# A change to a kernel

A Trainium2 kernel in raw Bass. Each change is traced through the code before it is run; then its result is given, and at the end why.

## The inputs

From the reference program:

~~~python
D_MODEL = 2048
BATCH = 1
SEQ = 256
DEPTH = 1
SSM_WIDTH = D_MODEL // 2
SSM_GROUP = 16
SSM_GROUPS = SSM_WIDTH // SSM_GROUP
SSM_STATE = 64
DT_MIN = 0.001
DT_MAX = 0.1
ATTN_HEADS = 8
HEAD_DIM = 128
ATTN_WIDTH = ATTN_HEADS * HEAD_DIM
MOBA_BLOCK = 256
MOBA_TOPK = 3
Q_BLOCK = 128
REL_BUCKETS = 32
REL_MAX_DIST = 128
D_FF = 4 * D_MODEL
N_MOD = 6
EPS = 1e-6
NEG_INF = -1e30
IN_WIDTH = SSM_WIDTH + 3 * ATTN_WIDTH + 2 * D_MODEL
D_RNN = 2048
N_RNN_BLOCKS = 8
RNN_BLOCK = D_RNN // N_RNN_BLOCKS
CONV_WIDTH = 4
LRU_C = 8.0
N_Q_HEADS = 32
N_KV_HEADS = 4
HEAD_DIM_2 = 64
Q_GROUP = N_Q_HEADS // N_KV_HEADS
WINDOW = 128
ATTN_BLOCK = 128
ROPE_THETA = 10000.0
D_FF_2 = 4 * D_MODEL
RMS_EPS = 1e-6
NEG_INF_2 = -1e30
IN_SPLITS = (D_RNN, D_RNN, N_Q_HEADS * HEAD_DIM_2, N_KV_HEADS * HEAD_DIM_2, N_KV_HEADS * HEAD_DIM_2, D_MODEL, D_MODEL)
IN_OFFSETS = tuple(int(o) for o in np.cumsum(IN_SPLITS)[:-1])
D_IN = int(sum(IN_SPLITS))
_drawn_inputs = setup_inputs
def setup_inputs(seed=0):
    out = dict(first_inputs(seed))
    for name, value in second_inputs(seed + 1).items():
        if name != "x":
            out[name + "_2"] = value
    return out
def setup_inputs(seed=0):
    import zlib
    import numpy as np
    out = dict(_drawn_inputs(seed))
    spreads = {}
    factors = {'rel_bias': 2.681,
     'norm_mix_g': 8.0,
     'ssm_a_re': 64.0,
     'ssm_a_im': 64.0,
     'ssm_log_dt': 64.0,
     'ssm_b_re': 64.0,
     'ssm_b_im': 64.0,
     'ssm_c_re': 64.0,
     'ssm_c_im': 64.0,
     'b_glu': 35.349,
     'norm_mlp_g': 5.078,
     'b_rg_a_2': 61.472,
     'b_rg_x_2': 8.0,
     'attn_sinks_2': 4.004,
     'conv_b_2': 3.519}
    for name, (base, spread) in spreads.items():
        noise = np.random.default_rng([zlib.crc32(name.encode()), seed]).standard_normal(out[name].shape)
        drawn = base * np.exp(spread * noise) if base else spread * noise
        out[name] = __import__('jax').numpy.asarray(drawn.astype(out[name].dtype))
    for name, factor in factors.items():
        out[name] = (out[name] * factor).astype(out[name].dtype)
    return out
~~~

## The kernel

This version passes the check below. Parts that the changes do not touch are left out, as marked.

~~~python
from contextlib import ExitStack
import math
import numpy as np
import concourse.bass as bass
from concourse import mybir
from concourse.alu_op_type import AluOpType as ALU
F32 = mybir.dt.float32
F32R = mybir.dt.float32r
I32 = mybir.dt.int32
ACT = mybir.ActivationFunctionType
AX = mybir.AxisListType.X
P = 128
T = 256
# ... lines 14 to 16 left out
SPN = 4
LOOK = 3
NW = 984
# ... lines 20 to 24 left out
EARLY = {46: (0,), 49: (1,), 52: (2,), 55: (3,), 59: (4,), 63: (5, 6, 7)}
TAKEN = {49: 0, 52: 1, 55: 2, 58: 3, 61: 4}
NEARLY = 8
NWIDE = 56
SSM0 = 11
STRIDE = 7
MAGIC = 12582912.0
TWO_PI = 2.0 * math.pi
GELU_C = 0.7978845608028654
GELU_A = 0.044715
def two_pi_parts():
    c1 = np.float32(6.28125)
# ... lines 37 to 80 left out
        self.sem = sem
# ... lines 82 to 84 left out
class Operand:
    def __init__(self, R, *blocks):
        self.R, self.blocks = R, blocks
    def hi(self, k, n=1):
        o = self.blocks[k // 8] * 4096 + (k % 8) * T
        return self.R[:, o:o + n * T]
# ... lines 91 to 101 stand in the diff
        return self.ids[-1]
def phase_tick(p):
    return SSM0 + p + p // STRIDE
# ... lines 105 to 107 left out
def woven(ticks, main, side):
    going = []
    for n in ticks:
        main(n)
        going += side(n)
        going = [g for g in going if next(g, "end") != "end"]
# ... lines 114 to 119 left out
def program(nc, ctx, I, out, scr_x, scr_b):
    def sb(name, shape, dt=F32):
        return ctx.enter_context(nc.sbuf_tensor(name, shape, dt))
    def sem(name):
        return ctx.enter_context(nc.semaphore(name))
    pe, act, vec, pool, sp = nc.tensor, nc.scalar, nc.vector, nc.gpsimd, nc.sync
    raw = sb("raw", [P, RAWN, 1024])
    whi = sb("whi", [P, SPN, 1024], F32R)
    wlo = sb("wlo", [P, SPN, 1024], F32R)
    R = sb("R", [P, 16384], F32R)
# ... lines 130 to 140 left out
    PS = ctx.enter_context(nc.psum_tensor("PS", [P, 8, 512], F32))
# ... lines 142 to 174 left out
    dt_, th_, a_, b_, c_, d_, g_ = (pv(i) for i in range(5, 12))
# ... lines 176 to 182 left out
    cos128, sin128, z_turn, z_first = dt_, th_, a_[:, 0:2], a_[:, 2:4]
# ... lines 184 to 200 left out
    g3 = lambda v, k=4: v.rearrange("p (k n) -> p k n", k=k)
    nb = lambda v, k=4: v.unsqueeze(1).broadcast_to([P, k, T])
    h, yg, ys, ya, mg, h2, hid = (Operand(R, *b) for b in ((0, 1), (2,), (0,), (3,), (1, 2), (0, 3), (1, 2)))
    HU, H, xc, YA, MG, H2, HID = (Operand(R, *b) for b in ((0, 3), (1, 2), (0, 3), (0, 3), (1, 2), (0, 3), (1, 2)))
# ... lines 205 to 211 left out
    vt, at, gt_ = Tally(), Tally(), Tally()
# ... lines 213 to 217 left out
    p_once = Points(sem("p_once"), "c", "cols", "bias", "stat2", "stat3", "stat3b", "stat4", "stat4b")
    x_turned, x_copied, sq_done, sq_used = sem("x_turned"), sem("x_copied"), sem("sq_done"), sem("sq_used")
    c_masked, b_made, m_turned, m_copied = sem("c_masked"), sem("b_made"), sem("m_turned"), sem("m_copied")
# ... lines 221 to 228 stand in the diff
    gelu_v, gelu_a, yg_ready = sem("gelu_v"), sem("gelu_a"), sem("yg_ready")
    bh_done, bh_copied, v_turned, v_copied = sem("bh_done"), sem("bh_copied"), sem("v_turned"), sem("v_copied")
# ... lines 231 to 237 left out
    hid_sq, hid_hi, hid_ready = sem("hid_sq"), sem("hid_hi"), sem("hid_ready")
# ... lines 239 to 250 left out
    panels, unit_src, panel_of = [], [], []
    def panel(name, i, W, k0, nkt, c0, operand, ready, freed, by_token=False):
        v = W.rearrange("(k p) n -> p k n", p=P)
        x = Panel(name, i, len(unit_src), nkt // 2, 2, operand, ready, freed, by_token)
        for u in range(nkt // 2):
            unit_src.append(v[:, k0 + 2 * u:k0 + 2 * u + 2, c0:c0 + 512])
            panel_of.append(x)
        panels.append(x)
        return x
    def rg_panel(name, p, W, freed):
        v = W.rearrange("o b (k p) j -> p (o b k) j", p=P)
        x = Panel(name, p, len(unit_src), 1, 4, xc, lambda k: (xc_ready, k // 4 + 1), freed)
        unit_src.append(v[:, 4 * p:4 * p + 4, :])
        panel_of.append(x)
        panels.append(x)
    w_in, w_in2 = w2("w_in"), w2("w_in_2")
    by_h = lambda k: (h_ready, k + 1)
    for i in range(2):
        panel("u", i, w_in, 0, 16, i * 512, h, by_h, (evac_a["u"], i + 1))
    turns = [0, 1, 2, 3, 8, 9, 10, 11, 4, 5, 6, 7, 12, 13, 14, 15]
    unit_src, panel_of = [unit_src[n] for n in turns], [panel_of[n] for n in turns]
    for x in panels:
        x.ids = [n for n in range(16) if panel_of[n] is x]
    for name, c0 in (("ga", 4096), ("gb", 6144)):
        for i in range(4):
            panel(name, i, w_in, 0, 16, c0 + i * 512, h, by_h, (evac_a[name], i + 1))
    for i in range(2):
        for name, c0 in (("q", 1024), ("k", 2048), ("v", 3072)):
            panel(name, i, w_in, 0, 16, c0 + i * 512, h, by_h, (evac_a[name], i + 1))
    for i in range(2):
        panel("glu", i, w2("w_glu"), 0, 8, i * 512, yg, lambda k: (yg_ready, k + 1), (ys_ready, i + 1))
    for i in range(4):
        panel("ps", i, w2("w_proj_ssm"), 0, 8, i * 512, ys, lambda k: (ys_ready, k // 4 + 1), (evac_v["ps"], i + 1))
    for i in range(4):
        panel("pa", i, w2("w_proj_attn"), 0, 8, i * 512, ya, lambda k: (ya_ready, k + 1), (evac_v["pa"], i + 1))
    for i in range(4):
        panel("w_out", i, w2("w_out"), 0, 16, i * 512, mg, lambda k: (mg_ready, k // 4 + 1), (evac_v["res1"], i + 1))
    def ffn(W1, W2, src, ready, hidden, c0, name2, freed2):
# ... lines 289 to 295 stand in the diff
    ffn(w2("w_ff1"), w2("w_ff2"), h2, lambda k: (h2_ready, k + 1), hid, 0, "ff2", evac_v["res2"])
    for i in range(4):
        panel("conv", i, w_in2, 0, 16, i * 512, H if i > 1 else HU,
              (lambda k: (H_ready, k + 1)) if i > 1 else (lambda k: (hu_ready, k + 1)), (evac_v["conv"], i + 1))
    by_H = lambda k: (H_ready, k + 1)
    for i in range(4):
        rg_panel("rg_a", i, I["w_rg_a_2"], (ra_a, 3 * i + 1))
        panel("Q", i, w_in2, 0, 16, 4096 + i * 512, H, by_H, (q_a, i + 1))
        rg_panel("rg_x", i, I["w_rg_x_2"], (rx_a, i + 1))
        panel("yr", i, w_in2, 0, 16, 2048 + i * 512, H, by_H, (yr_a, 3 * i + 1))
    panel("KV", 0, w_in2, 0, 16, 6144, H, by_H, (q_a, 6))
    for i in range(4):
        panel("gr", i, w_in2, 0, 16, 6656 + i * 512, H, by_H, (evac_a["gr"], i + 1))
    for i in range(4):
        panel("rp", i, w2("w_rnn_proj_2"), 0, 16, i * 512, xc, lambda k: (yr_ready, k // 4 + 1), (evac_v["rp"], i + 1))
    for i in range(4):
        panel("gt", i, w_in2, 0, 16, 8704 + i * 512, H, by_H, (evac_a["gt"], i + 1))
    for i in range(4):
        panel("ap", i, w2("w_attn_proj_2"), 0, 16, i * 512, YA, lambda k: (YA_ready, k // 4 + 1), (evac_v["ap"], i + 1))
    for i in range(4):
        panel("wo2", i, w2("w_out_2"), 0, 16, i * 512, MG, lambda k: (mg_ready, 4 + k // 4 + 1), (evac_a["wo"], i + 1))
    ffn(w2("w_mlp_up_2"), w2("w_mlp_down_2"), H2, lambda k: (H2_ready, k + 1), HID, 16, "o", evac_v["o"])
    assert len(unit_src) == NW
    end_of = {(x.name, x.i): x.last for x in panels}
# ... lines 320 to 326 stand in the diff
    units = []
    acc_groups = [(1, 0), (1, 1), (2, 0), (2, 1), (3, 0), (3, 1), (4, 0), (4, 1), (5, 0), (5, 1)]
    def ada_src(g, q, kt):
# ... lines 330 to 353 left out
    def prepared(n):
# ... lines 355 to 360 left out
        first = at_unit[min(n - 1 + LOOK, NW - 1)] + 1
        return range(first, at_unit[min(n + LOOK, NW - 1)] + 1)
# ... lines 363 to 385 left out
    def sync_program():
        for j, (kind, n, nk, src) in enumerate(units):
            if before(j) is not None:
                sp.wait_ge(*consumed(before(j)))
            sp.dma_start(words(j).rearrange("p (k n) -> p k n", k=nk), src).then_inc(raw_in[slot(j)], 16)
# ... lines 391 to 393 left out
                sp.dma_start(out[0, i * P:(i + 1) * P, q * 512:q * 512 + 512], Xt[:, i, q * 512:q * 512 + 512]).then_inc(out_saved, 16)
        sp.wait_ge(out_saved, 128)
        sp.wait_ge(x_saved, 16)
# ... lines 397 to 403 stand in the diff
        def condition():
            pe.wait_ge(c_in, 32)
            pe.transpose(PS[:, 6, 0:16], S0[0:16, :], ident[0:16, 0:16]).then_inc(p_once.sem, 1)
# ... lines 407 to 415 left out
        def x_turn():
# ... lines 417 to 419 left out
            for f2 in range(8):
                bank = 4 + f2 % 3
                if f2 >= 3:
                    pe.wait_ge(x_copied, f2 - 2)
                for i in range(2):
                    for j in range(2):
                        kt = 2 * f2 + j
                        t = pe.transpose(PS[:, bank, j * T + i * P:j * T + i * P + P], xn[:, i, kt * P:(kt + 1) * P], ident[:, :])
                t.then_inc(x_turned, 1)
                free[bank] = (x_copied, f2 + 1)
                if f2 % 2:
                    yield
        def stats(point, src, made, read, bank=4):
            pe.wait_ge(*made)
            pe.wait_ge(*v_once.at("ones"))
            wait_bank(bank)
            pe.matmul(PS[:, bank, 0:T], ones[:, :], src, start=True, stop=True).then_inc(p_once.sem, 1)
            free[bank] = read
        def stats_by_tile(point, ahead, first, read):
# ... lines 439 to 442 left out
            for m in range(4):
                pe.wait_ge(last_sq, first + m + 1)
# ... lines 445 to 470 left out
        def row_close(q):
            bank = row_close_bank[q]
            pe.wait_ge(row_copied, q + 1)
            if q:
                wait_bank(bank)
                wait_bank(bank + 1)
# ... lines 477 to 485 left out
        def acc_close(g, bank):
            a = fv(U + 1024 * g, 1024) if g < 2 else aacc[:, :]
            pe.wait_ge(acc_done, 16 * g + 16)
            wait_bank(bank)
# ... lines 490 to 521 left out
        def ssm():
            pe.wait_ge(m_copied, 8)
            for i in range(36):
                if i < 32:
                    ft, j = i // 4, i % 4
                    if i % 16 == 0:
                        pe.wait_ge(evac_a["u"], i // 16 + 1)
# ... lines 529 to 555 left out
        def turn_v(g):
            pe.wait_ge(evac_a["v"], g + 1)
# ... lines 558 to 564 left out
        def head(hd):
            w, ba = awv[:, hd % 3, :], 4 + hd % 3
            pt = w[:, 384:768]
            pe.wait_ge(evac_a["k"], hd // 4 + 1)
# ... lines 569 to 583 left out
            pe.matmul(PS[:, ba, 128:256], vn[:, 1, vh], pt[:, 256:384], start=False, stop=True,
                      skip_group_check=True).then_inc(av_done, 1)
# ... lines 586 to 592 left out
        def swap_halves(i, n, dst):
            pe.wait_ge(rope_in, 64)
            pe.wait_ge(q_a, i + 1)
            for m in range(n):
                bank = 4 + m // 2
                wait_bank(bank)
# ... lines 599 to 611 left out
        def pair(pr):
# ... lines 613 to 627 left out
            for x in range(2):
                o = x * 384
                for src, dst in ((256, 0), (0, 128), (128, 256)):
                    t = pe.transpose(PS[:, ba[x], dst:dst + P], s_[:, o + src:o + src + P], ident[:, :])
# ... lines 632 to 636 left out
            for x in range(2):
                hs = slice(64 * x, 64 * x + 64)
                o = x * 384
                pe.matmul(PS[hs, ba[0], 0:256], fv(VN + kv * 64, 64), pt[:, o:o + 256], start=True, stop=False, skip_group_check=True)
                t = pe.matmul(PS[hs, ba[0], 128:256], fv(VN + 256 + kv * 64, 64), pt[:, o + 256:o + 384], start=False, stop=True,
                              skip_group_check=True)
            t.then_inc(o2_done, 1)
            free[ba[0]] = free[ba[1]] = (o2_copied, pr + 1)
            yield
        def stats4b():
            pe.wait_ge(n_sum, SQ_END)
            wait_bank(4)
            for i in range(2):
                t = pe.matmul(PS[:, 4, i:i + 1], ss[:, i * P:i * P + P], ones[:, 0:1], start=True, stop=True)
            t.then_inc(p_once.sem, 1)
            free[4] = v_once.at("rs4")
            yield
        def turn_x():
            pe.wait_ge(n_sum, SQ_END)
            for j in range(8):
                i, q = j % 2, j // 2
                bank = 4 + j % 4
                wait_bank(bank)
                for m in range(4):
# ... lines 661 to 668 stand in the diff
                    condition()
                j = at_ada[n + NADA]
                if units[j][0] == "row":
                    row_matmuls(units[j][1], j)
                return
# ... lines 674 to 681 stand in the diff
                unit_by_token(x, u, s)
                return
            if x.nk == 2:
# ... lines 685 to 687 left out
                        for b in range(2) for jt in range(2) for kk in range(2)]
            asked, begun = None, set()
            for c, k, m in todo:
# ... lines 691 to 701 stand in the diff
            t.then_inc(unit_done, 1)
        def unit_by_token(x, u, s):
            for kk in range(2):
                k = 2 * u + kk
                w = slice(kk * 512, kk * 512 + 512)
                pe.wait_ge(*x.ready(k))
                for i in range(2):
                    o, first, end = PS[:, x.bank + i, :], k == 0, k == 2 * x.units - 1
                    hi, lo = (a[:, i * P:i * P + P] for a in (x.operand.hi(k), x.operand.lo(k)))
                    pe.matmul(o, hi, whi[:, s, w], start=first, stop=False)
                    pe.matmul(o, lo, whi[:, s, w], start=False, stop=False)
                    t = pe.matmul(o, hi, wlo[:, s, w], start=False, stop=end)
            t.then_inc(unit_done, 1)
        def side(n):
# ... lines 716 to 732 left out
            if n == end_of["k", 0] + 2:
                new.append(bias_tiles())
            if n in (end_of["v", 0], end_of["v", 1]):
                new.append(turn_v(0 if n == end_of["v", 0] else 1))
            new += [head(hd) for hd in range(8) if n == HEAD_TICK[hd]]
            if n == end_of["w_out", 3]:
                stats_by_tile("stat2", SQ_RES1 + 3, 0, a_once.at("std2"))
            if n == end_of["ff2", 15] + 5:
                new.append(stats3())
            for i in range(4):
                if n == end_of["Q", i]:
                    new.append(swap_halves(i, 4, fv(Q2 + 1024 * i, 1024)))
            if n == end_of["KV", 0]:
                new += [swap_halves(4, 2, fv(VT + 512, 512)), turn_v2()]
# ... lines 747 to 756 stand in the diff
    PAIR_TICK = [end_of["KV", 0] + 1 + 4 * (pr % 2) + 8 * (pr // 2) for pr in range(16)]
    MERGE_TICK = [end_of["rp", 3] + t for t in (1, 2, 3, 5)]
    def vector_program():
# ... lines 760 to 772 left out
        def angles():
            v.wait_ge(*a_once.at("dt"))
            v.tensor_tensor(a_, dt_, are, ALU.mult).then_inc(v_once.sem, 1)
# ... lines 776 to 801 left out
        def parameters():
            v.wait_ge(*v_once.at("turn"))
            v.wait_ge(*a_once.at("mag"))
            v.tensor_tensor(a_, mag, ec, ALU.mult).then_inc(v_own, 1)
            v.wait_ge(v_own, vt.one())
            v.tensor_scalar(a_, a_, -1.0, None, ALU.add).then_inc(v_own, 1)
# ... lines 808 to 819 left out
            v.tensor_tensor(d_, a_, are, ALU.mult).then_inc(v_own, 1)
# ... lines 821 to 830 left out
            v.tensor_tensor(g_, a_, aim, ALU.mult).then_inc(v_own, 1)
# ... lines 832 to 902 left out
        def norm1(q):
# ... lines 904 to 914 left out
            for n in range(10):
                if n > 1:
                    k = 8 * q + n - 2
                    v.wait_ge(n1_hi, k + 1)
                    v.scalar_tensor_tensor(h.lo(k), tile(k), mod[:, k:k + 1], h.hi(k).bitcast(F32),
                                           ALU.add, ALU.subtract).then_inc(h_ready, 1)
                if n < 8:
                    k = 8 * q + n
                    if n > 2:
                        v.wait_ge(h_ready, k - 2)
# ... lines 925 to 936 left out
        def ssm():
            for i in range(36):
                k = i - 1
                if 0 <= k < 32:
                    ft, j, bank = k // 4, k % 4, 4 + k % 2
# ... lines 942 to 958 left out
                if 0 <= k < 32:
                    v.wait_ge(rot_done, k + 1)
                    v.tensor_tensor(wA[:, 0, :], wA[:, 0, :], z[:, 0, :], ALU.add).then_inc(v_own, 1)
                    first = vt.one()
# ... lines 963 to 965 left out
                    v.wait_ge(v_own, first)
# ... lines 967 to 981 left out
        def gelu(ft):
# ... lines 983 to 1001 left out
            v.scalar_tensor_tensor(yg.lo(ft), x, 0.5, yg.hi(ft).bitcast(F32), ALU.mult, ALU.subtract).then_inc(yg_ready, 1)
        def head(hd):
# ... lines 1004 to 1011 left out
            first = vt.one()
            v.scalar_tensor_tensor(s_[:, 256:384], PS[:, ba, 256:384], SCALE1, bh[:, hd, 128:256], ALU.mult, ALU.add).then_inc(v_own, 1)
            second = vt.one()
            v.wait_ge(v_own, first)
# ... lines 1016 to 1028 left out
            v.tensor_tensor(ya.lo(hd), PS[:, ba, 0:256], ya.hi(hd).bitcast(F32), ALU.subtract).then_inc(ya_ready, 1)
        def glu(p, x):
# ... lines 1031 to 1033 left out
            for half in range(2):
# ... lines 1035 to 1038 left out
                v.tensor_tensor(t_, yg.hi(k, 2).bitcast(F32), yg.lo(k, 2).bitcast(F32), ALU.add).then_inc(v_own, 1)
# ... lines 1040 to 1042 left out
            v.scalar_tensor_tensor(ys.lo(4 * p, 4), full, 0.5, ys.hi(4 * p, 4).bitcast(F32), ALU.mult, ALU.subtract).then_inc(ys_ready, 1)
            yield
        def banks(x):
            return PS[:, x.bank:x.bank + 2, :].rearrange("p a n -> p (a n)")
        def gate1(x, off, done):
            g = fv(off + 1024 * x.i, 1024)
            v.wait_ge(*passed(x.name, x.i))
            v.scalar_tensor_tensor(g, g, 1.0, banks(x), ALU.add, ALU.mult).then_inc(done, 1)
            yield
        def gate2(x, off, off1, done, made, op, n0):
            g = fv(off + 1024 * x.i, 1024)
            v.wait_ge(*passed(x.name, x.i))
            v.wait_ge(made, 4)
            v.scalar_tensor_tensor(g, g, 1.0, banks(x), ALU.add, ALU.mult).then_inc(done, 1)
# ... lines 1057 to 1060 left out
            v.scalar_tensor_tensor(op.lo(4 * x.i, 4), g, 0.5, op.hi(4 * x.i, 4).bitcast(F32), ALU.mult, ALU.subtract).then_inc(mg_ready, 1)
        def residual(x, gate, done, n0):
            full, p = banks(x), x.i % 4
            v.wait_ge(*passed(x.name, x.i))
# ... lines 1065 to 1071 left out
            by_tile = done is evac_v["res1"] and p == 3
# ... lines 1073 to 1092 left out
        def norm2():
# ... lines 1094 to 1097 left out
            for n in range(10):
# ... lines 1099 to 1103 left out
                if n > 1:
                    for q in (2 * n - 4, 2 * n - 3):
                        v.wait_ge(n_hi, q + 1)
                        v.scalar_tensor_tensor(h2.lo(q), strip(q), mod[:, 48 + q:49 + q], h2.hi(q).bitcast(F32),
                                               ALU.add, ALU.subtract).then_inc(h2_ready, 1)
                if n > 4:
                    yield
# ... lines 1111 to 1118 stand in the diff
            k = 4 * (j % 4)
            v.tensor_tensor(op.lo(k, 4), r, op.hi(k, 4).bitcast(F32), ALU.subtract).then_inc(hid_ready, 1)
        def rope_tables():
# ... lines 1122 to 1136 left out
        def before_norm3(p):
            yield
            yield
            for m in range(4):
                k = 4 * p + m
                v.wait_ge(hu_hi, k + 1)
                v.scalar_tensor_tensor(HU.lo(k), xr3[:, k, :], gfp[:, k:k + 1], HU.hi(k).bitcast(F32), ALU.mult, ALU.subtract).then_inc(hu_ready, 1)
# ... lines 1144 to 1166 left out
            for n in range(10):
# ... lines 1168 to 1172 left out
                if n > 1:
                    for q in (2 * n - 4, 2 * n - 3):
                        v.wait_ge(n3_hi, q + 1)
                        v.tensor_tensor(H.lo(q), strip(q), H.hi(q).bitcast(F32), ALU.subtract).then_inc(H_ready, 1)
# ... lines 1177 to 1187 left out
        def convolve(x):
            p, full = x.i, banks(x)
            cw = lambda w, k: cols[:, C_CW + 16 * w + k:C_CW + 16 * w + k + 1]
            v.wait_ge(*passed("conv", p))
# ... lines 1192 to 1196 left out
            for m in range(4):
# ... lines 1198 to 1201 left out
                for e in (1, 2, 3):
# ... lines 1203 to 1206 left out
                    elif m == 3:
                        t.then_inc(evac_v["conv"], 1)
# ... lines 1209 to 1211 left out
            v.tensor_tensor(xc.lo(4 * p, 4), fv(XC + 1024 * p, 1024), xc.hi(4 * p, 4).bitcast(F32), ALU.subtract).then_inc(xc_ready, 1)
        def gate_a(p):
# ... lines 1214 to 1225 left out
            v.tensor_tensor(g3(gA), g3(gA), nb(nz), ALU.mult).then_inc(v_own, 1)
# ... lines 1227 to 1230 left out
            v.tensor_tensor(g3(gM), g3(gM), nb(nz), ALU.mult).then_inc(v_own, 1)
            v.wait_ge(v_own, vt.one())
            v.tensor_tensor(g3(gM), g3(gM), nb(zz), ALU.add).then_inc(ra_v, 1)
# ... lines 1234 to 1245 left out
        def gelu2(p):
# ... lines 1247 to 1261 left out
            v.tensor_tensor(xc.lo(4 * p, 4), g, xc.hi(4 * p, 4).bitcast(F32), ALU.subtract).then_inc(yr_ready, 1)
        def rope(i, dst, n, t_):
# ... lines 1264 to 1280 left out
            for j in range(4):
                src = dst[64 * (j % 2):64 * (j % 2) + 64, (j // 2) * T:(j // 2) * T + T]
# ... lines 1283 to 1327 left out
        def merged(i):
            yield
            v.wait_ge(YA_hi, i + 1)
            v.tensor_tensor(YA.lo(4 * i, 4), fv(Q2 + 1024 * i, 1024), YA.hi(4 * i, 4).bitcast(F32), ALU.subtract).then_inc(YA_ready, 1)
        def added_o(x):
            p, ch = x.i % 4, x.i // 4
            full, o = PS[:, x.bank:x.bank + 2, :], Ot[:, :, p * 512:p * 512 + 512]
            v.wait_ge(*passed("o", x.i))
            if ch == 0:
                v.wait_ge(n4_add, 3)
                v.wait_ge(H2_ready, 16)
                v.tensor_copy(o, full).then_inc(evac_v["o"], 1)
            else:
                v.wait_ge(evac_v["o"], x.i - 3)
                v.tensor_tensor(o, o, full, ALU.add).then_inc(evac_v["o"], 1)
            if x.i == 15:
                v.wait_ge(evac_v["o"], 16)
# ... lines 1345 to 1351 left out
        def norm4():
# ... lines 1353 to 1355 left out
            def scaled(p):
                o = f3(O + 1024 * p, 4)
                v.wait_ge(evac_a["wo"], p + 1)
                v.tensor_tensor(o, o, nb(rstd[:, :]), ALU.mult).then_inc(n4_v, 1)
            def low(p):
                for k in range(4 * p, 4 * p + 4):
                    v.wait_ge(n4_hi, k + 1)
                    v.scalar_tensor_tensor(H2.lo(k), xr3[:, k, :], gmp[:, k:k + 1], H2.hi(k).bitcast(F32),
                                           ALU.mult, ALU.subtract).then_inc(H2_ready, 1)
            v.wait_ge(evac_a["wo"], 1)
# ... lines 1366 to 1379 left out
            yield
            low(3)
            for p in range(4):
# ... lines 1383 to 1389 stand in the diff
            v.wait_ge(v_own, vt.one())
            v.reciprocal(rs2, rs4).then_inc(v_own, 1)
            v.wait_ge(v_own, vt.one())
# ... lines 1393 to 1412 left out
        def partial_sum(idx, j):
# ... lines 1414 to 1417 left out
            if kt == 0:
                if g == 0:
                    v.wait_ge(*v_once.at("cact"))
                elif g == 1:
                    v.wait_ge(sq_used, 4)
                elif g == 2:
# ... lines 1424 to 1430 left out
        def main(n):
            if n == -NADA:
                setup()
            for j in prepared(n):
# ... lines 1435 to 1437 left out
                elif kind == "w":
                    v.wait_ge(hi_done, i + 1)
                    v.tensor_tensor(wlo[:, i % SPN, :], words(j), whi[:, i % SPN, :].bitcast(F32), ALU.subtract).then_inc(lo_done, 1)
        def side(n):
# ... lines 1442 to 1464 left out
            if n == end_of["w_out", 3] + 1:
                new.append(norm2())
            if n == end_of["w_out", 3] + 5:
                new.append(rope_tables())
            new += [pair(pr) for pr in range(16) if n == PAIR_TICK[pr]]
            new += [merged(i) for i in range(4) if n == MERGE_TICK[i]]
            if n == PAIR_TICK[15] + 8:
# ... lines 1472 to 1477 stand in the diff
            if x.name == "glu":
                return [glu(i, x)]
            if x.name == "ps":
                return [gate1(x, GA, evac_v["ps"])]
            if x.name == "pa":
                return [gate2(x, GB, GA, evac_v["pa"], evac_v["ps"], mg, 0)]
            if x.name == "w_out":
                return [residual(x, mod[:, 32:48], evac_v["res1"], SQ_RES1)]
            if x.name == "ff1":
                return [hidden(x, hid if i < 16 else HID)]
            if x.name == "ff2":
                return [residual(x, mod[:, 80:96], evac_v["res2"], SQ_RES2 if i > 11 else None)] + [before_norm3(i - 12) for _ in range(i > 11)]
            if x.name == "conv":
# ... lines 1491 to 1501 left out
            if x.name == "rp":
                return [gate1(x, 0, evac_v["rp"])]
            if x.name == "ap":
                return [gate2(x, GT, 0, evac_v["ap"], evac_v["rp"], MG, 4)]
            if x.name == "wo2":
# ... lines 1507 to 1512 left out
    def scalar_program():
        a = act
        def setup():
# ... lines 1516 to 1534 left out
            for dst, src in small:
                a.dma_start(dst, src).then_inc(small_in, 16)
# ... lines 1537 to 1545 left out
            a.activation(mag, a_, ACT.Exp).then_inc(a_once.sem, 1)
# ... lines 1547 to 1549 left out
            for dst, src in ((relb[0:32, :], I["rel_bias"]), (hot[0:32, :], I["c_hot"]), (negr[0:8, :], I["c_neg"]), (part[:, :], I["c_part"])):
                a.dma_start(dst, src).then_inc(hot_in, 16)
# ... lines 1552 to 1557 left out
        def x_copies():
            for f2 in range(8):
                a.wait_ge(x_turned, f2 + 1)
                a.copy(fv(XT + f2 * 512, 512), PS[:, 4 + f2 % 3, :]).then_inc(x_copied, 1)
# ... lines 1562 to 1589 left out
        def matrices():
# ... lines 1591 to 1593 left out
            for table, ci in ((lb, 0), (lb, 1), (ct, 0), (ct, 1)):
# ... lines 1595 to 1597 left out
                for half in range(2):
                    n += 1
                    a.wait_ge(m_turned, n)
                    a.copy(table[:, ci, 4 * half:4 * half + 4, :], PS[:, 5 + half, :].rearrange("p (a n) -> p a n", a=4)).then_inc(m_copied, 1)
                    yield
        def norm1(q):
            for n in range(8):
                k = 8 * q + n
                a.wait_ge(n1_scaled, k + 1)
                a.activation(h.hi(k), PS[:, norm_bank[q] + n % 3, 0:T], ACT.Identity, bias=mod[:, k:k + 1]).then_inc(n1_hi, 1)
                if q == 0 and n % 2:
                    yield
        def banks(x):
            return PS[:, x.bank:x.bank + 2, :].rearrange("p a n -> p (a n)")
        def copied(x, dst, done):
            a.wait_ge(*passed(x.name, x.i))
            a.copy(dst, banks(x)).then_inc(done, 1)
        def tanh_half(x, dst, done):
            a.wait_ge(*passed(x.name, x.i))
            a.activation(dst, banks(x), ACT.Tanh, scale=0.5).then_inc(done, 1)
        def gelu(ft):
# ... lines 1619 to 1628 left out
            a.activation(yg.hi(ft), ss[:, :], ACT.Copy, scale=0.5).then_inc(gelu_a, 1)
        def bias_tiles():
            for i in range(4):
                a.wait_ge(bh_done, i + 1)
                a.copy(fv(BH + i * 512, 512), PS[:, 4 + i % 2, :]).then_inc(bh_copied, 1)
                yield
        def turned_v(g):
            for i in range(2):
                a.wait_ge(v_turned, 2 * g + i + 1)
                a.copy(vn[:, i, g * 512:g * 512 + 512], PS[:, 7, :]).then_inc(v_copied, 1)
                yield
        def head(hd):
# ... lines 1641 to 1650 left out
            a.copy(pt, PS[:, ba, 0:384]).then_inc(pt_copied, 1)
# ... lines 1652 to 1654 left out
            a.activation(ya.hi(hd), PS[:, ba, 0:256], ACT.Copy).then_inc(ya_hi, 1)
        def glu(p, x):
            full = banks(x)
            a.wait_ge(*passed("glu", p))
# ... lines 1659 to 1663 left out
            for half in range(2):
                a.wait_ge(glu_v, 2 * p + half + 1)
                a.activation(ys.hi(4 * p + 2 * half, 2), full[:, half * 512:half * 512 + 512], ACT.Copy, scale=0.5).then_inc(glu_hi, 1)
        def gate_hi(x, off, op, n0):
            a.wait_ge(mg_sum, n0 + x.i + 1)
            a.activation(op.hi(4 * x.i, 4), fv(off + 1024 * x.i, 1024), ACT.Copy, scale=0.5).then_inc(mg_hi, 1)
        def squares(src, n0, p):
# ... lines 1671 to 1674 left out
            a.activation(sqt, src, ACT.Square).then_inc(n_sq, 1)
        def last_squares(src, made):
            for m in range(4):
                if m < len(made):
                    a.wait_ge(*made[m])
                a.activation(sqt[:, m * T:m * T + T], src[:, m * T:m * T + T], ACT.Square).then_inc(last_sq, 1)
        def warm_sqrt():
            a.activation(der[:, 14, 1:2], eps[:, 0:1], ACT.Sqrt)
        def norm2():
            deviation("std2")
            a.wait_ge(*modacc_at(3, 1))
            for n in range(10):
                if 0 < n < 9:
                    for q in (2 * n - 2, 2 * n - 1):
                        a.wait_ge(n_scaled, q + 1)
                        a.activation(h2.hi(q), strip(q), ACT.Identity, bias=mod[:, 48 + q:49 + q]).then_inc(n_hi, 1)
                if n > 4:
                    yield
# ... lines 1693 to 1702 stand in the diff
            if ch:
                a.wait_ge(*passed(name2, 4 * ch - 1))
            a.activation(op.hi(4 * (j % 4), 4), r, ACT.Copy).then_inc(hid_hi, 1)
# ... lines 1706 to 1710 left out
        def before_norm3(p):
            a.wait_ge(evac_v["res2"], 12 + p + 1)
# ... lines 1713 to 1715 left out
            for m in range(4):
                k = 4 * p + m
                a.activation(HU.hi(k), xr3[:, k, :], ACT.Copy, scale=gfp[:, k:k + 1]).then_inc(hu_hi, 1)
# ... lines 1719 to 1735 left out
            for n in range(10):
                if 0 < n < 9:
                    for q in (2 * n - 2, 2 * n - 1):
                        a.wait_ge(n3_scaled, q + 1)
                        a.activation(H.hi(q), strip(q), ACT.Copy).then_inc(n3_hi, 1)
                yield
        def convolve(x):
# ... lines 1743 to 1745 left out
            else:
                a.wait_ge(*passed("conv", p))
                a.wait_ge(H_ready, 16)
            a.wait_ge(hid_ready, 16)
# ... lines 1750 to 1756 left out
            a.wait_ge(evac_v["conv"], p + 1)
            a.wait_ge(*passed("conv", 1))
            a.activation(xc.hi(4 * p, 4), fv(XC + 1024 * p, 1024), ACT.Copy).then_inc(xc_hi, 1)
        def gate_a(x):
            p, full = x.i, banks(x)
            a.wait_ge(*passed("rg_a", p))
# ... lines 1763 to 1778 left out
        def gate_x(x):
            p, full = x.i, banks(x)
            a.wait_ge(*passed("rg_x", p))
# ... lines 1782 to 1786 left out
        def gelu2(x):
            p, full = x.i, banks(x)
            a.wait_ge(*passed("yr", p))
# ... lines 1790 to 1799 left out
            a.activation(xc.hi(4 * p, 4), gY, ACT.Copy).then_inc(yr_a, 1)
        def keys_values(x):
            full = banks(x)
            a.wait_ge(*passed("KV", 0))
            a.wait_ge(rx_v, 4)
            a.copy(fv(VT + 512, 512), full[:, 0:512]).then_inc(q_a, 1)
            a.copy(fv(VT, 512), full[:, 512:1024]).then_inc(q_a, 1)
            yield
            a.wait_ge(v_turned, 5)
            a.copy(fv(VN, 512), PS[:, 6, :]).then_inc(v_copied, 1)
        def pair(pr):
# ... lines 1811 to 1834 left out
            a.copy(fv(Q2 + pr * T, 256), PS[:, ba[0], 0:256]).then_inc(o2_copied, 1)
        def merged(i):
            a.wait_ge(o2_copied, 4 * i + 4)
            a.wait_ge(*passed("rp", 3))
            a.activation(YA.hi(4 * i, 4), fv(Q2 + 1024 * i, 1024), ACT.Copy).then_inc(YA_hi, 1)
        def wo_evac(x):
            p, full = x.i, banks(x)
            a.wait_ge(*passed("wo2", p))
# ... lines 1843 to 1851 left out
            t.then_inc(evac_a["wo"], 1)
        def norm4():
            deviation("std4")
            def high(p):
                if p:
                    a.wait_ge(n4_add, p)
                for k in range(4 * p, 4 * p + 4):
                    if p == 0:
                        a.wait_ge(n4_v, k + 1)
                    a.activation(H2.hi(k), xr3[:, k, :], ACT.Copy, scale=gmp[:, k:k + 1]).then_inc(n4_hi, 1)
# ... lines 1862 to 1873 left out
                yield
        def turned_x():
            for j in range(8):
# ... lines 1877 to 1884 stand in the diff
            for i in range(2):
                a.activation(sqt[:, i * 512:i * 512 + 512], Ot[:, i, p * 512:p * 512 + 512], ACT.Square,
                             accum_out=sqs[:, 2 * p + i:2 * p + i + 1]).then_inc(f_sq, 1)
# ... lines 1888 to 1890 left out
        def main(n):
            if n == -NADA:
                setup()
            for j in prepared(n):
                if units[j][0] == "w":
# ... lines 1896 to 1899 left out
                    a.activation(whi[:, i % SPN, :], words(j), ACT.Copy).then_inc(hi_done, 1)
        def side(n):
# ... lines 1902 to 1916 left out
            if n == end_of["k", 0] + 2:
                new.append(bias_tiles())
            new += [head(hd) for hd in range(8) if n == HEAD_TICK[hd]]
            if n in (end_of["w_out", 2], end_of["wo2", 2]):
                warm_sqrt()
            if n == end_of["w_out", 3] + 1:
                new.append(norm2())
            if n == end_of["w_out", 3] + 8:
                rope_sines()
            new += [pair(pr) for pr in range(16) if n == PAIR_TICK[pr]]
            for i in range(4):
                if n == MERGE_TICK[i]:
# ... lines 1929 to 1935 stand in the diff
            return new
        def merged_later(i):
            merged(i)
# ... lines 1939 to 1942 left out
        def first_q(x):
# ... lines 1944 to 1946 left out
            copied(x, fv(Q, 1024), evac_a["q"])
        def evacuation(x):
            i = x.i
            if x.name == "u":
                if i == 0:
                    a.wait_ge(acc_turned, 2)
                copied(x, fv(U + 1024 * i, 1024), evac_a["u"])
            elif x.name == "ga":
                if i == 0:
                    a.wait_ge(h_ready, 16)
                    a.wait_ge(x_saved, 16)
                tanh_half(x, fv(GA + 1024 * i, 1024), evac_a["ga"])
            elif x.name == "gb":
                if i == 0:
                    a.wait_ge(z_used, 16)
                tanh_half(x, fv(GB + 1024 * i, 1024), evac_a["gb"])
            elif x.name in ("q", "k", "v"):
                if x.name == "q" and i == 0:
                    return [first_q(x)]
                copied(x, fv({"q": Q, "k": K, "v": V}[x.name] + 1024 * i, 1024), evac_a[x.name])
                if x.name == "v":
                    return [turned_v(i)]
            elif x.name == "glu":
                glu(i, x)
            elif x.name == "pa":
                return [once(gate_hi, x, GB, mg, 0)]
            elif x.name == "w_out":
                if i < 3:
                    a.wait_ge(evac_v["res1"], i + 1)
# ... lines 1976 to 2012 left out
    def pool_program():
# ... lines 2014 to 2084 left out
        def bias_loads():
# ... lines 2086 to 2088 left out
            for hd in range(8):
                src = bass.AP(tensor=scr_b.tensor, offset=scr_b.offset + hd * 384, ap=[[1, P], [1, T]])
                g.dma_start(fv(AW + hd * T, T), src).then_inc(bias_in, 16)
# ... lines 2092 to 2095 left out
        def rope_loads():
            for dst, src in ((sinb.bitcast(I32), I["positions_2"][0:1, :].broadcast_to([P, T])), (msk, I["c_mask"]),
                             (swp, I["c_swap"][:, 0:P]), (sink, I["attn_sinks_2"][0:1, :].broadcast_to([P, 32]))):
                g.dma_start(dst, src).then_inc(rope_in, 16)
# ... lines 2100 to 2105 left out
        def last_weight():
            g.wait_ge(evac_a["wo"], 4)
# ... lines 2108 to 2141 left out
def kernel(**inputs):
# ... lines 2143 to 2152 left out
    scr_b = nc.dram_tensor("scr_b", (8, 384), F32, kind="Internal").ap()
# ... lines 2154 to 2156 left out
~~~

## The check

Each version is built for the chip and then run in the instruction-level simulator with its race detector on. The run must end, and the outputs must be finite and agree with the reference within bounds. A version can fail by a data race, a semaphore race, a deadlock, NaN or inf, wrong values, a read of memory that it has not written, or a refusal by the build. The simulator fills memory that was never written with NaN and refuses most reads of bytes that still belong to an earlier tile.

## Change 1, to the kernel above

~~~diff
--- before.py
+++ after.py
@@ -91,11 +91,16 @@
     def lo(self, k, n=1):
         o = self.blocks[k // 8] * 4096 + 2048 + (k % 8) * T
         return self.R[:, o:o + n * T]
+    def both(self, k):
+        o = self.blocks[k // 8] * 4096
+        return self.R[:, o:o + 4096].rearrange("p (h k n) -> p h k n", h=2, k=8)[:, :, k % 8, :]
 class Panel:
     def __init__(self, name, i, first, units, nk, operand, ready, freed, by_token=False):
         self.name, self.i, self.first, self.units, self.nk = name, i, first, units, nk
         self.operand, self.ready, self.freed = operand, ready, freed
         self.by_token = by_token
+        self.two_sums = name == "ff1" and i not in (1, 3)
+        self.banks = 4 if self.two_sums else 2
         self.ids = list(range(first, first + units))
     @property
     def last(self):
@@ -221,8 +226,8 @@
     row_copied, row_turned, modrow, acc_turned, modacc = (sem(n) for n in (
         "row_copied", "row_turned", "modrow", "acc_turned", "modacc"))
     n1_scaled, n1_hi, h_ready = sem("n1_scaled"), sem("n1_hi"), sem("h_ready")
-    evac_a = {n: sem("a_" + n) for n in ("u", "ga", "gb", "q", "k", "v", "relu", "gr", "gt", "wo")}
-    evac_v = {n: sem("v_" + n) for n in ("ps", "pa", "res1", "res2", "conv", "rp", "ap", "o")}
+    evac_a = {n: sem("a_" + n) for n in ("u", "ga", "gb", "q", "k", "v", "gr", "gt", "wo")}
+    evac_v = {n: sem("v_" + n) for n in ("ps", "pa", "res1", "res2", "hid", "conv", "rp", "ap", "o")}
     e_done = sem("e_done")
     bu_done, rot_done, scan_done, z_used, post_done, y_done = (sem(n) for n in (
         "bu_done", "rot_done", "scan_done", "z_used", "post_done", "y_done"))
@@ -289,7 +294,7 @@
         for ch in range(4):
             for i in range(4):
                 j = c0 + 4 * ch + i
-                panel("ff1", j, W1, 0, 16, ch * 2048 + i * 512, src, ready, (evac_a["relu"], j + 1))
+                panel("ff1", j, W1, 0, 16, ch * 2048 + i * 512, src, ready, (evac_v["hid"], j + 1))
             for i in range(4):
                 panel(name2, 4 * ch + i, W2, ch * 16, 16, i * 512, hidden,
                       lambda k, j=c0 + 4 * ch: (hid_ready, j + k // 4 + 1), (freed2, 4 * ch + i + 1), name2 == "o")
@@ -320,7 +325,12 @@
     ends = {x.last: x for x in panels}
     place = {id(x): n for n, x in enumerate(panels)}
     for x in panels:
-        x.bank = 2 * (place[id(x)] % 2)
+        if x.name == "ff1":
+            x.bank = 4 * (x.i % 2)
+        elif x.name == "o" or x.name == "ff2" and x.i < 12:
+            x.bank = 2 * (x.i % 4)
+        else:
+            x.bank = 2 * (place[id(x)] % 2)
     def passed(name, i):
         return unit_done, end_of[name, i] + 1
     wada = w2("w_ada")
@@ -397,7 +407,7 @@
         sp.wait_ge(bias_saved, 16)
     ROW_CLOSE, NORM1 = [-31, len(TAKEN)], [-27, len(TAKEN) + 1]
     def tensor_program():
-        free = {4: None, 5: None, 6: None, 7: None}
+        free = {b: (h_ready, 8) if b < 4 else None for b in range(8)}
         def wait_bank(b):
             if free[b] is not None:
                 pe.wait_ge(*free[b])
@@ -661,8 +671,7 @@
                     t = pe.transpose(PS[:, bank, m * P:m * P + P], xr3[:, 4 * q + m, i * P:i * P + P], ident[:, :])
                 t.then_inc(f_turned, 1)
                 free[bank] = (f_copied, j + 1)
-                for e in range(4):
-                    yield
+                yield
         def main(n):
             if n < 0:
                 if n == -NADA:
@@ -674,8 +683,12 @@
             x = panel_of[n]
             u = x.ids.index(n)
             if u == 0:
-                at = place[id(x)]
-                pe.wait_ge(*(panels[at - 2].freed if at >= 2 else (h_ready, 8)))
+                mine = range(x.bank, x.bank + x.banks)
+                for b in mine:
+                    if b == x.bank or free[b] != free[b - 1]:
+                        wait_bank(b)
+                for b in mine:
+                    free[b] = x.freed
             pe.wait_ge(lo_done, n + 1)
             s = n % SPN
             if x.by_token:
@@ -691,11 +704,16 @@
                 if x.ready(k) != asked:
                     asked = x.ready(k)
                     pe.wait_ge(*asked)
-                bank = x.bank + m // 2
-                o = PS[:, bank, (m % 2) * T:(m % 2) * T + T]
+                bank = x.bank + m * x.banks // 4
                 end = u == x.units - 1 and (c, k, m) == [t for t in todo if t[2] == m][-1]
                 first = u == 0 and bank not in begun
                 begun.add(bank)
+                if x.two_sums:
+                    pe.matmul(PS[:, bank, :].rearrange("p (h n) -> p h n", h=2), whi[:, s, c:c + P], x.operand.both(k),
+                              start=first, stop=end, skip_group_check=True)
+                    t = pe.matmul(PS[:, bank, 0:T], wlo[:, s, c:c + P], x.operand.hi(k), start=False, stop=end, skip_group_check=True)
+                    continue
+                o = PS[:, bank, (m % 2) * T:(m % 2) * T + T]
                 pe.matmul(o, whi[:, s, c:c + P], x.operand.hi(k), start=first, stop=False, skip_group_check=True)
                 pe.matmul(o, whi[:, s, c:c + P], x.operand.lo(k), start=False, stop=False, skip_group_check=True)
                 t = pe.matmul(o, wlo[:, s, c:c + P], x.operand.hi(k), start=False, stop=end, skip_group_check=True)
@@ -747,10 +765,8 @@
             new += [pair(pr) for pr in range(16) if n == PAIR_TICK[pr]]
             if n == end_of["wo2", 3]:
                 stats_by_tile("stat4", SQ_WO + 3, 4, a_once.at("std4"))
-            if n == end_of["wo2", 3] + 14:
-                new.append(stats4b())
-            if n == end_of["wo2", 3] + 20:
-                new.append(turn_x())
+            if n == end_of["ff1", 19] + 3:
+                new += [stats4b(), turn_x()]
             return new
         woven(TICKS, main, side)
     HEAD_TICK = [end_of["v", 0] + 2] * 3 + [end_of["v", 0] + 10] + [end_of["v", 1] + 2] * 3 + [end_of["v", 1] + 11]
@@ -1111,8 +1127,14 @@
         def hidden(x, op):
             j = x.i
             r = ffr[:, j % 2, :]
-            v.wait_ge(evac_a["relu"], j + 1)
-            v.tensor_tensor(r, r, r, ALU.mult).then_inc(hid_sq, 1)
+            v.wait_ge(*passed("ff1", j))
+            if x.two_sums:
+                four = PS[:, x.bank:x.bank + 4, :]
+                v.tensor_tensor(g3(r), four[:, :, 0:T], four[:, :, T:2 * T], ALU.add).then_inc(evac_v["hid"], 1)
+            else:
+                v.tensor_copy(r, banks(x)).then_inc(evac_v["hid"], 1)
+            v.wait_ge(evac_v["hid"], j + 1)
+            v.scalar_tensor_tensor(r, r, 0.0, r, ALU.max, ALU.mult).then_inc(hid_sq, 1)
             yield
             yield
             v.wait_ge(hid_hi, j + 1)
@@ -1383,7 +1405,7 @@
                 yield
                 yield
                 add_squares(p, SQ_X)
-            yield
+        def token_factors():
             yield
             v.wait_ge(*p_once.at("stat4b"))
             v.tensor_scalar(rs4, PS[:, 4, 0:2], 1.0 / D, 1e-6, ALU.mult, ALU.add).then_inc(v_own, 1)
@@ -1472,6 +1494,8 @@
                 new.append(residual_norm())
             if n == end_of["wo2", 3]:
                 new.append(norm4())
+            if n == end_of["ff1", 19] + 3:
+                new.append(token_factors())
             return new
         def evacuation(x):
             i = x.i
@@ -1693,10 +1717,6 @@
         def hidden(x, op, name2):
             j = x.i
             r = ffr[:, j % 2, :]
-            a.wait_ge(*passed("ff1", j))
-            if j > 1:
-                a.wait_ge(hid_ready, j - 1)
-            a.activation(r, banks(x), ACT.Relu).then_inc(evac_a["relu"], 1)
             yield
             a.wait_ge(hid_sq, j + 1)
             ch = j % 16 // 4
@@ -1877,8 +1897,7 @@
                 i, q = j % 2, j // 2
                 a.wait_ge(f_turned, j + 1)
                 a.copy(Xt[:, i, q * 512:q * 512 + 512], PS[:, 4 + j % 4, :]).then_inc(f_copied, 1)
-                for e in range(4):
-                    yield
+                yield
         def token_squares(x):
             p = x.i % 4
             a.wait_ge(evac_v["o"], x.i + 1)
@@ -1929,7 +1948,7 @@
                     new.append(merged_later(i))
             if n == end_of["wo2", 3]:
                 new.append(norm4())
-            if n == end_of["wo2", 3] + 20:
+            if n == end_of["ff1", 19] + 3:
                 new.append(turned_x())
             if n == end_of["o", 14] - 2:
                 warm_sqrt()
~~~

### Trace

1. Hunks in order.
- `both(k)`: a view over the hi and lo halves of an operand block.
- `Panel`: `two_sums` for ff1 except i = 1 and 3, with 4 banks.
- Semaphores: `evac_a["relu"]` goes and `evac_v["hid"]` comes; ff1 `freed` follows.
- Banks: ff1 uses 0 or 4; `o` and ff2 below 12 use 0, 2, 4, 6; the rest keep `place % 2`.
- `free` covers 8 banks, with 0 to 3 starting at `(h_ready, 8)`.
- `turn_x` and `turned_x` yield once per j instead of four times.
- Panel start waits per bank.
- Matmul: hi and lo go as one 512-column moving operand.
- `stats4b`, `turn_x` and `turned_x` move to `end_of["ff1", 19] + 3`; `token_factors` is split from `norm4` and started there.
- `hidden` moves ReLU from ScalarE to VectorE.

2. `both(k)`: the block is 4096 columns, hi at 0 and lo at 2048. With h=2, k=8, n=256 the view `[:, :, k % 8, :]` is [128, 2, 256], at o + 256(k%8) and o + 2048 + 256(k%8). Those are exactly `hi(k)` and `lo(k)`. The output is 2 x 256 fp32 = 2 KiB, one bank.

3. Accumulation flags. For two sums, `bank = x.bank + m`, so each m owns a bank. At u = 0 its first matmul covers all 512 columns with `start`; the `wlo` matmul then adds in columns 0 to 255. For two banks, `m * 2 // 4` gives 0, 0, 1, 1, as before. These sums are sound.

4. Bank hand-over. ff1 16 takes banks 0 to 3 and 17 takes 4 to 7; 18 waits on the freed value `(hid, 17)` of 16, and 19 on `(hid, 18)`. Then o0 and o1 take 0 to 3, o2 takes 4 and 5, o3 takes 6 and 7. The skipped wait for equal neighbours is safe because it is the same condition on the same semaphore. ff1 1 and 3 use only 4 and 5. How every side task there waits is partly left out.

5. `hidden` on VectorE: the removed ScalarE waits were `passed("ff1", j)` and `hid_ready ≥ j - 1`. The first moved to VectorE. The second protected `ffr[:, j % 2]` against the VectorE read for j-2. The wait on `hid_hi` for j-2 covers ScalarE's read when that generator finishes before j starts, and VectorE's own read for j-2 is then covered through a later `lo_done`, TensorE's wait on it and `passed("ff1", j)`. Panels are 8 ticks apart and the generator yields twice, so it does.

6. Are its operands legal? `v.tensor_tensor(g3(r), four[:, :, 0:T], four[:, :, T:2 * T], ALU.add)` has both tensor inputs in PSUM. The Trainium skill's PSUM page says a VectorE instruction may take at most one tensor input from PSUM, and that given two the second is read as zeros with no error reported. The `whi * lo` sum would be lost on the chip. That is a real fault. Whether the builder refuses it, or the simulator models it, the Trainium skill does not say.

7. The fused ReLU square, `max(r, 0) * r`, equals relu(r)² for either sign. It waits `evac_v["hid"] ≥ j + 1`, so its same-engine read is ordered.

8. The moved side work. Let E = `end_of["ff1", 19]`. In `woven`, each tick runs `main(n)`, adds `side(n)`, then steps each generator once in that same tick. At E+3 TensorE first steps `stats4b`: it waits `n_sum ≥ SQ_END` and bank 4 (`hid ≥ 20`), writes `PS[:, 4, 0:2]`, sets `free[4] = v_once.at("rs4")` and yields.

9. Next in the same TensorE tick `turn_x` starts at j = 0, bank 4. `wait_bank(4)` therefore emits a wait for `rs4`. No tick lies between them; formerly `stats4b` came at +14 and `turn_x` at +20. So TensorE stops in tick E+3 until VectorE makes `rs4`.

10. When does VectorE make it? `token_factors` is added at E+3, but its first statement is `yield`. That step ends in tick E+3 with nothing issued. The `stat4b` wait and the first instructions towards `rs4` come only in the side part of tick E+4, after `main(E+4)`.

11. What must `main(E+4)` on VectorE wait for? `prepared(n)` covers the units after n-1+LOOK up to n+LOOK; with LOOK = 3 that is unit E+7. Its code is `v.wait_ge(hi_done, i + 1)`, that is `hi_done ≥ E+8`. The increment comes from `a.activation(whi[...]).then_inc(hi_done, 1)` in ScalarE's `main(E+4)`.

12. Can ScalarE reach its `main(E+4)`? At E+3 its side adds `turned_x`, whose loop at j = 0 has no yield before `a.wait_ge(f_turned, j + 1)`. ScalarE thus stops in tick E+3 for `f_turned ≥ 1`, raised by TensorE's `turn_x` j = 0 after its `rs4` wait.

13. The cycle closes: TensorE (E+3) waits for `rs4`; VectorE's `rs4` code stands behind its wait for `hi_done ≥ E+8`; ScalarE's increment stands behind its wait for `f_turned ≥ 1`; that increment stands behind TensorE's `rs4` wait. Could earlier work supply any of the three? Tick E+3 prepares only up to unit E+6, so `hi_done` stands at E+7. No earlier `turn_x` instance raises `f_turned`, and the `rs4` point follows the `stat4b` read. Each queue holds its later instructions behind the blocked wait.

14. Remaining places. Without the cycle, `turn_x` would run through E+10, and o2 begins at E+17 with waits on banks 4 and 5. The later start of `Xt` still precedes the closing `o` panels.

15. Weighing. The cycle needs no special schedule: each wait has a value short by one that nothing ahead of it can supply. The two-PSUM add is executed earlier, but its consequence would be a wrong value, judged only in a finished run; a refusal by the build would precede both, yet no printed line establishes one. The forecast is that the run stops in tick E+3 and E+4 of the second feed-forward block.

Verdict before the run: it deadlocks (chance of passing: 5 in 100).

### Result

The version was refused by the build.

~~~text
AssertionError: tensor_tensor: in0 and in1 cannot both be in PSUM; an instruction reads at most one non-scalar input from PSUM (copy one to SBUF first)
  line 2157, in program: vector_program()
  line 1535, in vector_program: woven(TICKS, main, side)
  line 118, in woven: going = [g for g in going if next(g, "end") != "end"]
  line 1133, in hidden: v.tensor_tensor(g3(r), four[:, :, 0:T], four[:, :, T:2 * T], ALU.add).then_inc(evac_v["hid"], 1)
~~~

## Trying a fix

Step 6: `in0` and `in1` are `four[:, :, 0:T]` and `four[:, :, T:2 * T]` at line 1133, both PSUM. One half must pass through `r`, after the old `hid_ready` guard. Steps 8 to 13's cycle is mended too, by spacing `turn_x` and `turned_x` from `stats4b`.

~~~diff
--- before.py
+++ after.py
@@ -767,5 +767,7 @@
                 stats_by_tile("stat4", SQ_WO + 3, 4, a_once.at("std4"))
             if n == end_of["ff1", 19] + 3:
-                new += [stats4b(), turn_x()]
+                new.append(stats4b())
+            if n == end_of["ff1", 19] + 9:
+                new.append(turn_x())
             return new
         woven(TICKS, main, side)
@@ -1129,7 +1131,11 @@
             r = ffr[:, j % 2, :]
             v.wait_ge(*passed("ff1", j))
+            if j > 1:
+                v.wait_ge(hid_ready, j - 1)
             if x.two_sums:
                 four = PS[:, x.bank:x.bank + 4, :]
-                v.tensor_tensor(g3(r), four[:, :, 0:T], four[:, :, T:2 * T], ALU.add).then_inc(evac_v["hid"], 1)
+                v.tensor_copy(g3(r), four[:, :, T:2 * T]).then_inc(v_own, 1)
+                v.wait_ge(v_own, vt.one())
+                v.tensor_tensor(g3(r), four[:, :, 0:T], g3(r), ALU.add).then_inc(evac_v["hid"], 1)
             else:
                 v.tensor_copy(r, banks(x)).then_inc(evac_v["hid"], 1)
@@ -1949,5 +1955,5 @@
             if n == end_of["wo2", 3]:
                 new.append(norm4())
-            if n == end_of["ff1", 19] + 3:
+            if n == end_of["ff1", 19] + 9:
                 new.append(turned_x())
             if n == end_of["o", 14] - 2:
~~~

The add now has one PSUM input, and its copied half is complete before it is read. With E = `end_of["ff1", 19]`, `rs4` has the old six ticks of room, and `turn_x` runs from E+9 to E+16, before `o` panel 18's place, that is o2 at E+17, needs banks 4 and 5. The main risk is a left-out side task that meets a four-bank panel, or a left-out wait on the moved values; a pass is likelier than not. Chance of passing: 72 in 100.

The patched version passed the check.

The build accepts the add with one PSUM input, and the run ends within bounds: the patch cures the fault. It does not show that the added `hid_ready` wait or the six-tick spacing was needed, since neither was tested alone, and the patched version was not run on a chip. VectorE gives up a single-pass evacuation for a copy, a wait and an add. The forecast's "`o` panel 18's place" is false: o2 has i = 2.

## Why change 1 failed

The rule is the one on the Trainium skill's PSUM page: a VectorE instruction takes at most one tensor input from PSUM. It holds for two views of one PSUM tensor as for two tensors. Before the change the form did not arise: ScalarE evacuated the banks with `a.activation(r, banks(x), ACT.Relu)`, which has one tensor input, and VectorE multiplied `r` by `r` in SBUF.

On a chip. The build refuses this version, so no program exists and nothing reaches a chip.

The trace in hindsight. Step 6 quoted the guilty line and the right rule. Step 15 then ranked it behind the cycle with "yet no printed line establishes one". The rule and both `PS` operands were printed, and the check names a refusal by the build as a way to fail. Step 15 itself said that a refusal would precede both other faults, so an operand pair that breaks a stated rule should have ranked first. Its claim that the add's consequence would be a wrong value, judged only in a finished run, is false here, and so are its forecast of a stopped run and the verdict of a deadlock.

The cycle of steps 8 to 13 recounts correctly, but no run reached it, because the build stopped first. The patched version does not have it: `stats4b` and `token_factors` still start at E+3, while `turn_x` and `turned_x` start at E+9. ScalarE is therefore free at E+4 to raise the `hi_done` that VectorE needs before its code towards `rs4`.

To carry over. When a change moves a PSUM evacuation into a two-input VectorE instruction, check which memory each tensor input lies in. Two tensor inputs in PSUM, pointer scalars not counted, break an operand rule that this builder asserts, so that fault ranks before any fault that needs a run.
